# A change to a kernel

A Trainium2 kernel in raw Bass. Each change is traced through the code before it is run; then its result is given, and at the end why.

## The inputs

From the reference program:

~~~python
D_MODEL = 1024
BATCH = 1
SEQ = 256
DEPTH = 2
HEAD_DIM = 64
GROUP_HEADS = 4
GROUP_WIDTH = GROUP_HEADS * HEAD_DIM
N_GROUPS = 4
MIX_WIDTH = N_GROUPS * GROUP_WIDTH
ROPE_THETA = 10000.0
EPS = 1e-6
Q_BLOCK = 128
NEG = -1e30
MLA_Q_RANK = 192
MLA_KV_RANK = 128
MLA_NOPE = 64
MLA_ROPE = 32
MLA_V = 64
MLA_QK = MLA_NOPE + MLA_ROPE
SWA_KV_HEADS = 2
WINDOW = 128
MOBA_BLOCK = 256
MOBA_TOPK = 3
D_FF = 2816
CONV_WIDTH = 3
PLE_DIM = 256
SB_COLS = 3 * GROUP_WIDTH
MLA_COLS = MLA_Q_RANK + MLA_KV_RANK + MLA_ROPE
SWA_COLS = GROUP_WIDTH + 2 * SWA_KV_HEADS * HEAD_DIM
MOBA_COLS = 3 * GROUP_WIDTH
OFF_SB = 0
OFF_MLA = OFF_SB + SB_COLS
OFF_SWA = OFF_MLA + MLA_COLS
OFF_MOBA = OFF_SWA + SWA_COLS
N_IN = OFF_MOBA + MOBA_COLS
kernel_name = 'hybrid_parallel_head_groups_block'
_drawn_inputs = setup_inputs
def setup_inputs(seed: int = 0) -> dict:
    key = jax.random.key(seed)
    ks = jax.random.split(key, 32)
    f32 = jnp.float32
    def nrm(k, shape, fan_in):
        return jax.random.normal(k, shape, f32) * (fan_in ** -0.5)
    def gain(k, shape):
        return 1.0 + 0.05 * jax.random.normal(k, shape, f32)
    L = DEPTH
    return {
        'x': jax.random.normal(ks[0], (BATCH, SEQ, D_MODEL), f32),
        'p': jax.random.normal(ks[1], (DEPTH, BATCH, SEQ, PLE_DIM), f32),
        'positions': jnp.tile(jnp.arange(SEQ, dtype=jnp.int32)[None, :], (BATCH, 1)),
        'attn_norm': gain(ks[2], (L, D_MODEL)),
        'w_in': nrm(ks[3], (L, D_MODEL, N_IN), D_MODEL),
        'mla_q_norm': gain(ks[4], (L, MLA_Q_RANK)),
        'mla_w_uq': nrm(ks[5], (L, MLA_Q_RANK, GROUP_HEADS * MLA_QK), MLA_Q_RANK),
        'mla_kv_norm': gain(ks[6], (L, MLA_KV_RANK)),
        'mla_w_ukv': nrm(ks[7], (L, MLA_KV_RANK, GROUP_HEADS * (MLA_NOPE + MLA_V)), MLA_KV_RANK),
        'mla_q_gain': gain(ks[8], (L, MLA_QK)),
        'mla_k_gain': gain(ks[9], (L, MLA_QK)),
        'swa_q_gain': gain(ks[10], (L, HEAD_DIM)),
        'swa_k_gain': gain(ks[11], (L, HEAD_DIM)),
        'swa_sinks': 0.5 * jax.random.normal(ks[12], (L, GROUP_HEADS), f32),
        'moba_q_gain': gain(ks[13], (L, HEAD_DIM)),
        'moba_k_gain': gain(ks[14], (L, HEAD_DIM)),
        'group_norm': gain(ks[15], (L, MIX_WIDTH)),
        'w_o': nrm(ks[16], (L, MIX_WIDTH, D_MODEL), MIX_WIDTH * 2 * DEPTH),
        'ffn_norm': gain(ks[17], (L, D_MODEL)),
        'w_up': nrm(ks[18], (L, D_MODEL, 2 * D_FF), D_MODEL),
        'conv_w': nrm(ks[19], (L, CONV_WIDTH, 2 * D_FF), CONV_WIDTH),
        'conv_b': 0.01 * jax.random.normal(ks[20], (L, 2 * D_FF), f32),
        'w_down': nrm(ks[21], (L, D_FF, D_MODEL), D_FF * 2 * DEPTH),
        'ple_proj': nrm(ks[22], (L, PLE_DIM, D_MODEL), PLE_DIM * 2 * DEPTH),
        'ple_gate': nrm(ks[23], (L, D_MODEL, D_MODEL), D_MODEL),
    }
def setup_inputs(seed=0):
    import zlib
    import numpy as np
    out = dict(_drawn_inputs(seed))
    spreads = {}
    factors = {'mla_q_norm': 4.667,
     'mla_q_gain': 4.278,
     'mla_k_gain': 4.526,
     'swa_q_gain': 4.066,
     'swa_k_gain': 4.485,
     'swa_sinks': 64.0,
     'moba_q_gain': 4.8,
     'moba_k_gain': 4.567,
     'conv_b': 8.0}
    for name, (base, spread) in spreads.items():
        noise = np.random.default_rng([zlib.crc32(name.encode()), seed]).standard_normal(out[name].shape)
        drawn = base * np.exp(spread * noise) if base else spread * noise
        out[name] = __import__('jax').numpy.asarray(drawn.astype(out[name].dtype))
    for name, factor in factors.items():
        out[name] = (out[name] * factor).astype(out[name].dtype)
    return out
~~~

## The kernel

This version passes the check below. Parts that the changes do not touch are left out, as marked.

~~~python
from contextlib import ExitStack
import numpy as np
import concourse.bass as bass
from concourse import mybir
F32 = mybir.dt.float32
F32R = mybir.dt.float32r
BF16 = mybir.dt.bfloat16
I32 = mybir.dt.int32
ALU = mybir.AluOpType
ACT = mybir.ActivationFunctionType
AX = mybir.AxisListType
P = 128
D = 1024
SEQ = 256
DEPTH = 2
TT = SEQ // P
KT = D // P
H = 4
HD = 64
GW = H * HD
# ... lines 21 to 41 left out
RING = 3
(M_MLA_A, M_MLA_B, M_SB_Q, M_SB_K, M_SB_V, M_MOBA_Q, M_MOBA_K, M_SWA_Q, M_SWA_KV, M_MOBA_V
 ) = range(10)
WIN_PARTS = [(OFF_MLA, MLA_COLS, 0, KT // 2), (OFF_MLA, MLA_COLS, KT // 2, KT // 2),
             (OFF_SB, 256, 0, KT), (OFF_SB + 256, 256, 0, KT), (OFF_SB + 512, 256, 0, KT),
             (OFF_MOBA, 256, 0, KT), (OFF_MOBA + 256, 256, 0, KT),
             (OFF_SWA, 256, 0, KT), (OFF_SWA + 256, 256, 0, KT), (OFF_MOBA + 512, 256, 0, KT)]
WO_ROWS = [(0, 2), (2, 2), (6, 1), (7, 1), (4, 2)]
# ... lines 50 to 56 stand in the diff
U_LOOP = U_FFN + 2 + 3 * (LOOP_FROM - 1)
U_AFTER = U_LOOP + 6 * LOOPS
U_PROJ = U_AFTER
# ... lines 60 to 67 stand in the diff
COLS = ([n * w for _, w, _, n in WIN_PARTS] + [n * D for _, n in WO_ROWS]
        + [SLOT] * (U_GATE - U_FFN) + [n * D for _, n in GATE_ROWS])
assert len(COLS) == UNITS and max(COLS) == SLOT
# ... lines 71 to 77 left out
ST_L = _cols(8)
# ... lines 79 to 89 left out
ST_ALL = _at[0]
# ... lines 91 to 104 stand in the diff
    "x_done": 4, "tables": 1, "sg_landed": 16, "uq_landed": 16, "uq2_landed": 16,
# ... lines 106 to 117 left out
def build(nc, x_in, p_in, positions, w_in, w_uq, w_ukv, norm_gains, small_gains, w_o, w_up,
          conv_rows, w_down, ple_proj, ple_gate, out):
    with ExitStack() as ctx:
        def sb(name, shape, dt=F32):
            return ctx.enter_context(nc.sbuf_tensor(name, shape, dt))
        def sem(name):
            return ctx.enter_context(nc.semaphore(name))
        raw = sb("raw", [P, RING, SLOT])
        wh = sb("wh", [P, RING, SLOT], F32R)
        wl = sb("wl", [P, RING, SLOT], F32R)
        x = sb("x", [P, TT, D])
        hn = sb("hn", [P, TT, D])
        hT = sb("hT", [P, KT, SEQ])
        hT_h = sb("hT_h", [P, KT, SEQ], F32R)
        hT_l = sb("hT_l", [P, KT, SEQ], F32R)
# ... lines 133 to 174 left out
        ps = ctx.enter_context(nc.psum_tensor("ps", [P, 8, 512], F32))
# ... lines 176 to 183 left out
        tmp2 = tmp[:].rearrange("p (t n) -> p t n", t=TT)
# ... lines 185 to 190 stand in the diff
        out_landed = sem("out_landed")
        consts_made = sem("consts_made")
        rope_step, rope_arg, rope_sin = sem("rope_step"), sem("rope_arg"), sem("rope_sin")
        rope_done = sem("rope_done")
        dve_step, pool_step = sem("dve_step"), sem("pool_step")
        F = {name: sem(name) for name in PER_LAYER}
        block = ctx.enter_context(nc.Block())
        def before(layer):
            return {name: layer * count for name, count in PER_LAYER.items()}
        def quarter(i):
            half, t = divmod(i, 2)
            return t, slice(half * 512, (half + 1) * 512)
        def stat(a, n=1):
            return st[:, a:a + n]
        def per_head(ap, width):
# ... lines 206 to 213 stand in the diff
                sp.dma_start(x[:, t, :], x_in[0, t * P:(t + 1) * P, :]).then_inc(x_landed[t], 16)
            for layer in range(DEPTH):
                base = before(layer)
# ... lines 217 to 228 stand in the diff
                    return w[layer][k * P:(k + n) * P, :].rearrange("(k p) n -> p k n", p=P)
                def load_up(s, half, u, turn=0):
                    w = w_up[layer].rearrange("(k p) n -> p k n", p=P)
                    load(w[:, :, bass.ds(s * 256 + half * DFF, 256)], u, turn)
# ... lines 233 to 254 left out
            for i in range(4):
                t, c = quarter(i)
                sp.wait_ge(F["x_done"], 4 * (DEPTH - 1) + i + 1)
                sp.dma_start(out[0, t * P:(t + 1) * P, c], x[:, t, c]).then_inc(out_landed, 16)
            sp.wait_ge(out_landed, 16 * 4)
        @block.gpsimd
        def _(pool):
# ... lines 262 to 264 left out
            for j in range(HD // 2):
                freq = float(np.float32(ROPE_THETA ** (-2.0 * j / HD)))
                last = pool.memset(inv_freq[:, j:j + 1], freq)
            last.then_inc(consts_made, 1)
# ... lines 269 to 286 left out
            for layer in range(DEPTH):
# ... lines 288 to 298 stand in the diff
                                               stat(ST_X + 2, TT), ALU.add))
                    chained(mean(ST_X + 4, TT, D))
# ... lines 301 to 309 left out
                def heads_root(a, kh, rs, n):
                    m = TT * (H + kh)
                    pool.wait_ge(F["sums_ready"], base["sums_ready"] + n)
# ... lines 313 to 317 left out
                def make_tables():
                    for i, c in enumerate((S_SWAQ, S_SWAK, S_MOBAQ, S_MOBAK)):
                        def gain(a, n):
                            return sg[:, a:a + n].unsqueeze(1).broadcast_to([P, TT, n])
                        for o, table, g in (
# ... lines 323 to 325 left out
                            last = pool.tensor_tensor(o, table, g, ALU.mult)
                    last.then_inc(F["tables"], 1)
# ... lines 328 to 331 left out
                pool.wait_ge(F["sums_ready"], base["sums_ready"] + 1)
# ... lines 333 to 335 left out
                pool.wait_ge(F["sums_ready"], base["sums_ready"] + 2)
# ... lines 337 to 360 left out
        def _(act):
# ... lines 362 to 381 left out
            for layer in range(DEPTH):
                base = before(layer)
                def high(u, turn=0):
                    slot, n = u % RING, COLS[u]
                    act.wait_ge(raw_landed[slot],
                                (turn * (6 // RING) + (layer * (UNITS // RING) + u // RING + 1)) * 16)
                    act.wait_ge(w_used, turn * 6 + (layer * UNITS + u + 1))
                    act.activation(wh[:, slot, 0:n], raw[:, slot, 0:n], ACT.Copy
                                   ).then_inc(h_made, 1)
# ... lines 391 to 397 stand in the diff
                def copied(dst, src, ready, n, done, **kw):
                    if ready == "unit":
                        unit_done(act, layer, n)
                    else:
                        act.wait_ge(F[ready], base[ready] + n)
                    act.activation(dst, src, ACT.Copy, **kw).then_inc(F[done], 1)
# ... lines 404 to 427 left out
                def junk(t):
# ... lines 429 to 435 stand in the diff
                    act.wait_ge(F["xT_ready"], base["xT_ready"] + 2 * half + 1)
# ... lines 437 to 442 stand in the diff
                        act.activation(table, tmp[:, a:a + 64].rearrange("p (t n) -> p t n", t=TT),
                                       ACT.Sin).then_inc(rope_sin, 1)
                for t in range(TT):
                    copied(pr[:, 0, t, 0:MLA_COLS], ps[:, t, 0:MLA_COLS], "unit", M_MLA_B,
                           "pr_ready")
                for t in range(TT):
# ... lines 449 to 462 stand in the diff
                              ).then_inc(F["ng_landed"], 16)
                if layer + 1 < DEPTH:
                    act.wait_ge(F["hn_ready"], base["hn_ready"] + 4)
                    act.dma_start(ng[:, 0:D], norm_gains[layer + 1, 0:D].partition_broadcast(P)
# ... lines 467 to 472 left out
                act.wait_ge(F["sums_ready"], base["sums_ready"] + 1)
                act.activation(rot[:, :, 0:H * QK], mq.rearrange("p t h n -> p t (h n)"),
                               ACT.Square).then_inc(F["squared"], 1)
                act.wait_ge(F["conv_T"], base["conv_T"] + 1)
                for t in range(TT):
                    act.activation(
                        tmp[:, t * 256:(t + 1) * 256].rearrange("p (h n) -> p h n", h=H),
# ... lines 480 to 485 stand in the diff
                    act.activation(sb_e[:, c], ps[:, 4 + b, :], ACT.Abs).then_inc(F["sb_abs"], 1)
                for b in range(3):
                    c = slice(b * 512, (b + 1) * 512)
# ... lines 489 to 491 left out
                for b in range(3):
                    c = slice(b * 512, (b + 1) * 512)
# ... lines 494 to 509 stand in the diff
                    act.activation(sb_e[:, c], ps[:, 4 + b, :], ACT.Exp
                                   ).then_inc(F["sb_probs"], 1)
# ... lines 512 to 517 left out
                act.wait_ge(F["pr_ready"], base["pr_ready"] + 6)
# ... lines 519 to 524 stand in the diff
                           "moba_T", 1 + t, "mobaT_ready")
                exps(0, RS_MLA, DENS[0])
                unit_done(act, layer, M_MOBA_V)
# ... lines 528 to 533 stand in the diff
                           ps[:, 2 + t, 0:384].rearrange("p (k n) -> p k n", k=3),
# ... lines 535 to 540 stand in the diff
# ... lines 541 to 548 left out
                high(16)
                act.wait_ge(F["groups_T"], base["groups_T"] + 4)
# ... lines 551 to 557 stand in the diff
                    bank = 4 + 2 * par
                    high(u, turn)
                    high(u + 1, turn)
# ... lines 561 to 582 left out
                with act.Fori(0, LOOPS) as turn:
                    for j in range(2):
# ... lines 585 to 591 stand in the diff
                    t, c = quarter(b)
                    if b < 3:
                        act.wait_ge(F["gate_ready"], base["gate_ready"] + b + 1)
# ... lines 595 to 603 left out
        def _(pe):
            pe.sem_inc(w_used, RING)
            pe.wait_ge(consts_made, 12)
# ... lines 607 to 617 stand in the diff
                    pe.matmul(dst, a_h, b_l, start=False, stop=False, skip_group_check=True)
                    return pe.matmul(dst, a_l, b_h, start=False, stop=stop,
                                     skip_group_check=True)
                def project(u, banks, col, quarters=None):
                    slot, (_, w, k0, n) = unit(u), WIN_PARTS[u]
                    for t in range(TT):
# ... lines 624 to 642 stand in the diff
# ... lines 643 to 648 left out
                        mm.then_inc(F["xT_ready"], 1)
                def wide(u, n, k0, act_h, act_l, first, last, banks=0, name=None, turn=0,
                         split=None, order=range(4), free=None):
                    slot = unit(u, turn)
                    for i, b in enumerate(order):
# ... lines 654 to 656 left out
                        tok = slice(t * P, (t + 1) * P)
                        if split is not None:
                            pe.wait_ge(F["xT_low"], base["xT_low"] + split + max(b + 1, 2))
# ... lines 660 to 668 left out
                def scores(g, q, k, prev_mask, order=PAIRED):
                    def tile_0(heads):
                        for h in heads:
                            o = ps[:, 4, h * P:(h + 1) * P]
                            pe.matmul(o, q(h)[:, 0:P], k(h)[:, 0:P], start=(h == 0), stop=False,
                                      skip_group_check=True)
                            mm = pe.matmul(o, ident_b[:], causal[:], start=False, stop=True,
                                           skip_group_check=True)
# ... lines 677 to 720 left out
# ... lines 721 to 726 stand in the diff
# ... lines 727 to 740 left out
                for t in range(TT):
                    tok = slice(t * P, (t + 1) * P)
# ... lines 743 to 747 left out
                pe.wait_ge(F["pr_ready"], base["pr_ready"] + 2)
# ... lines 749 to 752 left out
                for b in range(2):
                    for j in range(2):
# ... lines 755 to 758 left out
                        mm = pe.matmul(o[:, 0:P], ident_b[:], above[:], start=False, stop=True,
                                       skip_group_check=True)
# ... lines 761 to 782 left out
                pe.wait_ge(F["pr_ready"], base["pr_ready"] + 4)
# ... lines 784 to 786 left out
                pe.wait_ge(F["sb_soft"], base["sb_soft"] + 3)
                for b in range(2):
# ... lines 789 to 797 left out
                    mm.then_inc(F["sb_minus"], 1)
                pe.matmul(ps[:, 6, :], neg_tri[:], sb_sp[:, 1024:1536], start=False, stop=True,
                          skip_group_check=True).then_inc(F["sb_minus"], 1)
                project(M_SWA_KV, (2, 3), 256)
                pe.wait_ge(F["sb_probs"], base["sb_probs"] + 3)
# ... lines 803 to 813 left out
                def group_T(n):
# ... lines 815 to 821 left out
                    mm.then_inc(F["groups_T"], 1)
                def project_out(n, between=None, free=None):
                    k0, m = WO_ROWS[n]
                    last = n == len(WO_ROWS) - 1
                    slot = unit(U_WO + n)
                    for b in range(4):
# ... lines 828 to 830 left out
# ... lines 831 to 840 stand in the diff
# ... lines 841 to 848 left out
                pe.wait_ge(F["pr_ready"], base["pr_ready"] + 6)
                pe.wait_ge(F["v_ready"], base["v_ready"] + 4)
# ... lines 851 to 857 stand in the diff
                pe.wait_ge(F["v_ready"], base["v_ready"] + 6)
                pe.wait_ge(F["swa_qk"], base["swa_qk"] + 1)
                for t in range(TT):
# ... lines 861 to 863 left out
# ... lines 864 to 870 stand in the diff
                       GROUPED)
# ... lines 872 to 878 stand in the diff
# ... lines 879 to 886 left out
                pe.wait_ge(F["mix_ready"], base["mix_ready"] + 4)
# ... lines 888 to 890 left out
                def up(s, par, u, turn=0, first=False):
                    for half in range(2):
                        slot = unit(u + half, turn)
# ... lines 894 to 896 left out
                        for j in range(2):
# ... lines 898 to 904 stand in the diff
                                    k == 0, k == KT - 1)
                        mm.then_inc(w_used, 1)
                def down(s, par, u, first=False, last=False, turn=0):
# ... lines 908 to 921 left out
                pe.wait_ge(F["conv_done"], base["conv_done"] + 4 * (STEPS - 1))
                wide(U_PROJ, 2, 0, pT_h, pT_l, True, True, banks=4, order=(2, 3, 0, 1),
                     free=(2, "conv_done", 4 * STEPS))
                down(STEPS - 1, 0, U_DOWN, last=True)
                x_T(x, 0, ("x_mlp", 0))
# ... lines 927 to 933 stand in the diff
# ... lines 934 to 962 left out
            def rope_tables():
# ... lines 964 to 970 left out
                last.then_inc(rope_done, 1)
                dve.wait_ge(rope_done, 1)
            for layer in range(DEPTH):
# ... lines 974 to 981 left out
                def x_low(n, bank):
                    for k in range(4):
                        half, t = divmod(k, 2)
                        o = (slice(None), slice(4 * half, 4 * half + 4), slice(t * P, (t + 1) * P))
                        dve.wait_ge(F["xT_high"], base["xT_high"] + n + k + 1)
                        tt(hT_l[o], ps[:, bank + k, :].rearrange("p (k n) -> p k n", k=4),
                           hT_h[o].bitcast(F32), ALU.subtract).then_inc(F["xT_low"], 1)
                def rotate(i, c, n):
# ... lines 990 to 993 left out
                    last = tt(r, src, gc[:, i].unsqueeze(2).broadcast_to([P, TT, n, HD]), ALU.mult)
                    for a in range(2):
                        last = tt(o[:, :, :, a * w:(a + 1) * w],
# ... lines 997 to 1000 left out
                def rotated(kh, name):
                    if kh == H:
                        tt(rot[:], rot[:], tmp2, ALU.add).then_inc(F[name], 1)
                        return
                    for t in range(TT):
                        order = [ap[:, t, 0:GW].rearrange("p (a b n) -> p b a n", a=2, b=2)
                                 for ap in (rot, tmp2)]
                        tt(pr[:, 1, t, 0:GW].rearrange("p (b a n) -> p b a n", a=2, b=2),
                           *order, ALU.add)
# ... lines 1010 to 1015 stand in the diff
# ... lines 1016 to 1027 left out
                def row_max(g, rs, order=PAIRED, sinks=None):
                    if g:
                        dve.wait_ge(F["probs_ready"], base["probs_ready"] + 8 * g)
                    for part in range(PARTS):
                        heads = part_heads(order, part)
                        def col(a):
# ... lines 1034 to 1045 left out
                        chained(tt(col(MX), col(MX), col(rs), ALU.mult))
                        chained(tt(col(MX), col(MX), sink, ALU.max))
                        ts(col(NB), col(MX), -1.0, None, ALU.mult
# ... lines 1049 to 1054 stand in the diff
                        dve.tensor_copy(pt[:, PART_COLS[part]], ps[:, PART_BANKS[part], :]
# ... lines 1056 to 1067 left out
                def group_norm(n):
                    dve.wait_ge(F["roots"], base["roots"] + 6 + n)
                    c = GROUP_ORDER[n] * GW
                    for t in range(TT):
                        last = stt(hn[:, t, c:c + GW], hn[:, t, c:c + GW],
                                   stat(ST_G + 4 * n + 2 + t),
                                   ng[:, G_GROUP + c:G_GROUP + c + GW], ALU.mult, ALU.mult)
                    last.then_inc(F["group_done"], 1)
                dve.wait_ge(F["gain_landed"], base["gain_landed"] + 16)
                norm(0)
                for half in range(2):
                    dve.wait_ge(F["xT_ready"], base["xT_ready"] + 2 * half + 2)
# ... lines 1080 to 1085 stand in the diff
                dve.wait_ge(F["sg_landed"], base["sg_landed"] + 16)
                dve.wait_ge(F["squared"], base["squared"] + 2)
                for a, c, w in ((ST_L, 0, QR), (ST_L + 2, QR, KVR), (ST_PE, QR + KVR, PE_DIM)):
                    last = dve.tensor_reduce(stat(a, 2), rot[:, :, c:c + w], AX.X, ALU.add)
                sums_made(last, 1)
                def rope32(o, src, scratch, shape):
# ... lines 1092 to 1098 left out
                    for a in range(2):
                        last = tt(two[(*at, slice(a * 16, a * 16 + 16))],
# ... lines 1101 to 1105 left out
                chained(tt(kp, pr[:, 0, :, QR + KVR:MLA_COLS],
                           sg[:, S_MLAK + NOPE:S_MLAK + QK].unsqueeze(1)
# ... lines 1108 to 1113 stand in the diff
                        v = pr[:, 0, t, c:c + w]
                        last = stt(v, v, stat(ST_L + 4 + 2 * j + t), sg[:, g:g + w], ALU.mult,
                                   ALU.mult)
                    last.then_inc(F["lat_done"], 1)
# ... lines 1118 to 1123 stand in the diff
                                  AX.X, ALU.add)
# ... lines 1125 to 1139 left out
                tt(k8, k8, sg[:, S_MLAK:S_MLAK + NOPE].unsqueeze(1).broadcast_to([P, 8, NOPE]),
                   ALU.mult)
# ... lines 1142 to 1152 stand in the diff
                rotate(2, 0, H)
# ... lines 1154 to 1159 stand in the diff
                                ).then_inc(F["group_out"], 1)
                dve.wait_ge(F["squared"], base["squared"] + 7)
                head_sums(ST_S, 2, tmp2, 4)
                keys_scaled(ST_S, 2, 5)
# ... lines 1164 to 1169 stand in the diff
                probs_out(0)
# ... lines 1171 to 1180 stand in the diff
                dve.wait_ge(F["sink_exp"], base["sink_exp"] + 1)
                chained(tt(stat(DENS[2], 8), stat(DENS[2], 8), stat(SNK, 8), ALU.add))
# ... lines 1183 to 1185 left out
                tt(pT_l[:], ps[:, 4, :].rearrange("p (k n) -> p k n", k=2), pT_h[:].bitcast(F32),
                   ALU.subtract).then_inc(F["pT_low"], 1)
                def add_to_x(name, unit, done):
                    for b in range(4):
# ... lines 1190 to 1194 left out
                        tt(x[:, t, c], x[:, t, c], ps[:, b, :], ALU.add).then_inc(F[done], 1)
# ... lines 1196 to 1202 stand in the diff
                        d = 2 - tap
                        for i in range(4):
# ... lines 1205 to 1207 left out
                            dve.wait_ge(F[before], base[before] + s * 4 + (2 * half + 2 if tap else i + 1))
# ... lines 1209 to 1213 left out
                    tt(g, g, cv[par][:, 2:4, :], ALU.mult).then_inc(F["prod"], 1)
# ... lines 1215 to 1217 left out
                for s in range(LOOP_FROM):
                    mlp(s, s % 2)
                with dve.Fori(0, LOOPS) as turn:
# ... lines 1221 to 1227 stand in the diff
                    unit_done(dve, layer, U_PROJ)
                    tt(hn[:, t, c], ps[:, 4 + b, :], hn[:, t, c], ALU.mult
                       ).then_inc(F["ple_term"], 1)
                    dve.wait_ge(F["ple_term"], base["ple_term"] + b + 1)
                    tt(x[:, t, c], x[:, t, c], hn[:, t, c], ALU.add).then_inc(F["x_done"], 1)
# ... lines 1233 to 1258 left out
~~~

## The check

Each version is built for the chip and then run in the instruction-level simulator with its race detector on. The run must end, and the outputs must be finite and agree with the reference within bounds. A version can fail by a data race, a semaphore race, a deadlock, NaN or inf, wrong values, a read of memory that it has not written, or a refusal by the build. The simulator fills memory that was never written with NaN and refuses most reads of bytes that still belong to an earlier tile.

## Change 1, to the kernel above

~~~diff
--- before.py
+++ after.py
@@ -50,7 +50,10 @@
 GATE_ROWS = [(0, 1), (1, 2), (3, 1), (4, 2), (6, 2)]
 U_WO = len(WIN_PARTS)
 U_FFN = U_WO + len(WO_ROWS)
-WHOLE = U_FFN
+WHOLE = (M_MLA_A, M_MLA_B, U_FFN - 1)
+LOWS = [0]
+for _u in range(U_FFN):
+    LOWS.append(LOWS[-1] + (_u not in WHOLE))
 STEPS = FT // 2
 LOOP_FROM = 3
 LOOPS = (STEPS - LOOP_FROM) // 2
@@ -60,8 +63,7 @@
 U_DOWN = U_PROJ + 1
 U_GATE = U_DOWN + 1
 UNITS = U_GATE + len(GATE_ROWS)
-SPLIT = UNITS - WHOLE
-assert UNITS % RING == 0 and LOOPS * 2 + LOOP_FROM == STEPS and WHOLE % RING == 0
+assert UNITS % RING == 0 and LOOPS * 2 + LOOP_FROM == STEPS
 MAGIC = 1.5 * 2.0 ** 23
 TWO_PI = [6.28125, 0.0019353071693331003, 1.0253691153482577e-11]
 SLOT = 2048
@@ -91,14 +93,14 @@
 GROUP_ORDER = [SB, MLA, MOBA, SWA]
 PER_LAYER = {
     "x_squared": 8, "roots": 10, "hn_ready": 8, "xT_ready": 12, "hT_act": 2, "hT_dve": 2,
-    "xT_high": 8, "xT_low": 8, "pr_ready": 6, "squared": 7, "sums_ready": 4, "ssk_ready": 1,
+    "xT_high": 12, "xT_low": 12, "pr_ready": 6, "squared": 7, "sums_ready": 4, "ssk_ready": 1,
     "lat_done": 2, "lat_T": 2, "cT_ready": 2, "mla_up": 2, "mla_up_ready": 4, "v_ready": 6,
     "mla_qk": 2, "mla_T": 2, "mT_ready": 4, "conv_T": 1, "conv_ready": 1, "moba_qk": 1,
     "moba_T": 2, "mobaT_ready": 2, "swa_qk": 1, "swa_T": 2, "swaT_ready": 2, "sbT_ready": 2,
     "scores_ready": 9, "half_scores": 3, "half_z": 1, "softmax_bias": 9, "sink_arg": 3,
     "sink_exp": 1, "probs_ready": 24, "probs_T": 9, "pt_ready": 9, "pv_ready": 4,
     "group_out": 4, "group_sq": 8, "group_done": 4, "sb_z": 3, "sb_abs": 3, "sb_exp": 3,
-    "sb_log": 3, "sb_soft": 3, "sb_minus": 3, "sb_probs": 3, "groups_T": 4, "mix_ready": 4,
+    "sb_log": 3, "sb_soft": 3, "sb_minus": 3, "sb_probs": 3, "groups_T": 4, "mix_ready": 4, "mix_low": 3,
     "wo_done": 3, "x_mid": 4, "tap2": 4 * STEPS, "tap1": 4 * STEPS, "conv_done": 4 * STEPS,
     "silu": STEPS, "prod": STEPS, "g_high": STEPS, "g_low": STEPS, "p_T": 1, "pT_high": 1,
     "pT_low": 1, "down_done": 3, "x_mlp": 4, "gate_ready": 3, "sigmoid": 4, "ple_term": 4,
@@ -185,6 +187,7 @@
         raw_landed = [sem(f"raw_landed{n}") for n in range(RING)]
         h_made = sem("h_made")
         l_made = sem("l_made")
+        ffn_l_made = sem("ffn_l_made")
         w_used = sem("w_used")
         x_landed = [sem(f"x_landed{t}") for t in range(TT)]
         pos_landed = sem("pos_landed")
@@ -206,8 +209,13 @@
             return ap.unsqueeze(2).broadcast_to([P, ap.shape[1], width])
         def unit_done(eng, layer, u, turn=0):
             eng.wait_ge(w_used, turn * 6 + (layer * UNITS + u + 1 + RING))
-        def split_count(layer, u):
-            return layer * SPLIT + max(u + 1 - WHOLE, 0)
+        def highs(layer, u):
+            return layer * (UNITS - len(WHOLE)) + u + 1 - len(WHOLE) if u >= U_FFN else (
+                layer * (UNITS - len(WHOLE)) + LOWS[u + 1])
+        def lows(layer, u):
+            return layer * LOWS[U_FFN] + LOWS[u + 1]
+        def ffn_lows(layer, u):
+            return layer * (UNITS - U_FFN) + (u + 1 - U_FFN)
         @block.sync
         def _(sp):
             for t in range(TT):
@@ -217,12 +225,14 @@
                 def load(src, u, turn=0):
                     slot, k = u % RING, src.shape[1]
                     before = u - RING
-                    if 0 <= before < WHOLE:
+                    if before in WHOLE:
                         sp.wait_ge(w_used, layer * UNITS + (before + 1 + RING))
-                    elif before >= WHOLE:
-                        sp.wait_ge(l_made, turn * 6 + split_count(layer, before))
+                    elif before >= U_FFN:
+                        sp.wait_ge(ffn_l_made, turn * 6 + ffn_lows(layer, before))
+                    elif before >= 0:
+                        sp.wait_ge(l_made, lows(layer, before))
                     elif layer:
-                        sp.wait_ge(l_made, split_count(layer - 1, before + UNITS))
+                        sp.wait_ge(ffn_l_made, ffn_lows(layer - 1, before + UNITS))
                     sp.dma_start(raw[:, slot, 0:COLS[u]].rearrange("p (k n) -> p k n", k=k),
                                  src).then_inc(raw_landed[slot], 16)
                 def rows(w, k, n):
@@ -288,11 +298,11 @@
                 base = before(layer)
                 def low(u, turn=0):
                     slot, n = u % RING, COLS[u]
-                    pool.wait_ge(h_made, turn * 6 + split_count(layer, u))
+                    pool.wait_ge(h_made, turn * 6 + highs(layer, u))
                     pool.wait_ge(w_used, turn * 6 + (layer * UNITS + u + 1))
                     pool.tensor_tensor(wl[:, slot, 0:n], raw[:, slot, 0:n],
                                        wh[:, slot, 0:n].bitcast(F32), ALU.subtract
-                                       ).then_inc(l_made, 1)
+                                       ).then_inc(ffn_l_made, 1)
                 def x_root(n):
                     pool.wait_ge(F["x_squared"], base["x_squared"] + 4 * n + 4)
                     chained(pool.tensor_tensor(stat(ST_X + 4, TT), stat(ST_X, TT),
@@ -391,7 +401,7 @@
                 def x_high(n, bank):
                     for k in range(4):
                         half, t = divmod(k, 2)
-                        act.wait_ge(F["xT_ready"], base["xT_ready"] + n + 4 + k + 1)
+                        act.wait_ge(F["xT_ready"], base["xT_ready"] + n + k + 1)
                         act.activation(hT_h[:, 4 * half:4 * half + 4, t * P:(t + 1) * P],
                                        ps[:, bank + k, :].rearrange("p (k n) -> p k n", k=4),
                                        ACT.Copy).then_inc(F["xT_high"], 1)
@@ -429,7 +439,7 @@
                     return lat[:, 768 + t * GW:768 + (t + 1) * GW]
                 def group_mix(n):
                     g = GROUP_ORDER[n]
-                    copied(hT[:, 2 * g:2 * g + 2, :],
+                    copied((hT if n == 3 else hT_h)[:, 2 * g:2 * g + 2, :],
                            ps[:, 7, :].rearrange("p (k n) -> p k n", k=2),
                            "groups_T", n + 1, "mix_ready")
                 for half in range(2):
@@ -437,6 +447,8 @@
                     act.activation(hT[:, 4 * half:4 * half + 4, 0:P],
                                    ps[:, 4 + 2 * half, :].rearrange("p (k n) -> p k n", k=4),
                                    ACT.Copy).then_inc(F["hT_act"], 1)
+                x_high(0, 4)
+                high(2)
                 if layer == 0:
                     act.wait_ge(rope_arg, 1)
                     for table, a in ((rope_s[:, :, 32:64], 0), (rope_c[:, :, 0:32], 64)):
@@ -449,14 +461,17 @@
                     act.wait_ge(F["pr_ready"], base["pr_ready"] + t + 1)
                     act.activation(rot[:, t, 0:MLA_COLS], pr[:, 0, t, 0:MLA_COLS], ACT.Square
                                    ).then_inc(F["squared"], 1)
+                high(3)
                 copied(qkT_sb[:, 0:2, :], ps[:, 2, :].rearrange("p (k n) -> p k n", k=2),
                        "unit", M_SB_Q, "sbT_ready", scale=HD ** -0.5)
+                high(4)
                 for t in range(TT):
                     copied(cT[:, :, t * P:(t + 1) * P],
                            ps[:, 4 + t, 0:384].rearrange("p (k n) -> p k n", k=3),
                            "lat_T", 1 + t, "cT_ready")
                 copied(qkT_sb[:, 2:4, :], ps[:, 3, :].rearrange("p (k n) -> p k n", k=2),
                        "unit", M_SB_K, "sbT_ready")
+                high(5)
                 act.dma_start(p_sb[:], p_in[layer, 0].rearrange("(t p) n -> p t n", p=P)
                               ).then_inc(F["p_landed"], 16)
                 act.dma_start(ng[:, D:3 * D], norm_gains[layer, D:3 * D].partition_broadcast(P)
@@ -480,6 +495,8 @@
                         mkv[:, t, :, 0:NOPE], ACT.Square).then_inc(F["squared"], 1)
                 for t in range(TT):
                     copied(v_sb[:, t, :], ps[:, t, 0:256], "unit", M_SB_V, "v_ready")
+                high(6)
+                high(7)
                 for b in range(3):
                     c = slice(b * 512, (b + 1) * 512)
                     act.wait_ge(F["sb_z"], base["sb_z"] + b + 1)
@@ -494,16 +511,19 @@
                     act.wait_ge(F["sb_exp"], base["sb_exp"] + b + 1)
                     act.activation(sb_e[:, c], sb_e[:, c], ACT.Ln, bias=1.0
                                    ).then_inc(F["sb_log"], 1)
+                high(8)
                 for t in range(TT):
                     copied(pr[:, 1, t, :], ps[:, 2 + t, :], "unit", M_MOBA_K, "pr_ready")
                 act.wait_ge(F["pr_ready"], base["pr_ready"] + 4)
                 act.wait_ge(F["sums_ready"], base["sums_ready"] + 2)
                 act.activation(rot[:], pr[:, 1], ACT.Square).then_inc(F["squared"], 1)
+                high(9)
                 for t in range(TT):
                     for a in range(2):
                         copied(mT[0:QK, a, :, t * P:(t + 1) * P],
                                ps[0:QK, a, :].rearrange("p (k n) -> p k n", k=H),
                                "mla_T", 1 + t, "mT_ready")
+                high(10)
                 for b in range(3):
                     c = slice(b * 512, (b + 1) * 512)
                     act.wait_ge(F["sb_minus"], base["sb_minus"] + b + 1)
@@ -519,6 +539,7 @@
                 act.activation(tmp2[:, :, 0:384], pr[:, 1, :, 0:384], ACT.Square
                                ).then_inc(F["squared"], 1)
                 group_squares(0)
+                high(11)
                 for t in range(TT):
                     copied(qkT_moba[:, :, t * P:(t + 1) * P],
                            ps[:, t, :].rearrange("p (k n) -> p k n", k=4),
@@ -528,6 +549,7 @@
                 group_mix(0)
                 for t in range(TT):
                     copied(v_moba[:, t, :], ps[:, 2 + t, 0:256], "unit", M_MOBA_V, "v_ready")
+                high(12)
                 group_squares(1)
                 for t in range(TT):
                     copied(qkT_swa[:, :, t * P:(t + 1) * P],
@@ -535,6 +557,7 @@
                            "swa_T", 1 + t, "swaT_ready")
                 exps(1, RS_MOBA, DENS[1])
                 group_mix(1)
+                high(13)
                 group_squares(2)
                 exps(2, RS_SWA, DENS[2], GROUPED)
                 act.wait_ge(F["sink_arg"], base["sink_arg"] + PARTS)
@@ -551,7 +574,7 @@
                 for i in range(4):
                     act.wait_ge(F["x_mid"], base["x_mid"] + i + 1)
                     x_square(i).then_inc(F["x_squared"], 1)
-                x_high(0, 4)
+                x_high(4, 4)
                 if layer + 1 < DEPTH:
                     load_small(layer + 1)
                 def mlp(s, par, this, u, turn=0):
@@ -585,7 +608,7 @@
                         s = LOOP_FROM + j
                         mlp(turn * 2 + s, s % 2, unit_gate(s), unit_gate(s + 1), turn)
                 high(U_GATE + 1)
-                x_high(4, 0)
+                x_high(8, 0)
                 for n in range(2, len(GATE_ROWS)):
                     high(U_GATE + n)
                 for b in range(4):
@@ -607,11 +630,13 @@
             for layer in range(DEPTH):
                 base = before(layer)
                 def unit(u, turn=0):
-                    if u < WHOLE:
+                    if u in WHOLE:
                         pe.wait_ge(raw_landed[u % RING],
                                    (layer * (UNITS // RING) + u // RING + 1) * 16)
+                    elif u < U_FFN:
+                        pe.wait_ge(l_made, lows(layer, u))
                     else:
-                        pe.wait_ge(l_made, turn * 6 + split_count(layer, u))
+                        pe.wait_ge(ffn_l_made, turn * 6 + ffn_lows(layer, u))
                     return u % RING
                 def split_product(dst, a_h, a_l, b_h, b_l, start, stop):
                     pe.matmul(dst, a_h, b_h, start=start, stop=False, skip_group_check=True)
@@ -624,19 +649,24 @@
                         if quarters is not None:
                             pe.wait_ge(F[("hT_act", "hT_dve")[t]], base[("hT_act", "hT_dve")[t]] + quarters + 1)
                         for i in range(n):
-                            mm = pe.matmul(ps[:, banks[t], col:col + w],
-                                           hT[:, k0 + i, t * P:(t + 1) * P],
-                                           raw[:, slot, i * w:(i + 1) * w], start=k0 + i == 0,
-                                           stop=k0 + i == KT - 1, skip_group_check=True)
+                            k, c, tok = k0 + i, slice(i * w, (i + 1) * w), slice(t * P, (t + 1) * P)
+                            o = ps[:, banks[t], col:col + w]
+                            if u in WHOLE:
+                                mm = pe.matmul(o, hT[:, k, tok], raw[:, slot, c], start=k == 0,
+                                               stop=k == KT - 1, skip_group_check=True)
+                            else:
+                                mm = split_product(o, hT_h[:, k, tok], hT_l[:, k, tok],
+                                                   wh[:, slot, c], wl[:, slot, c], k == 0,
+                                                   k == KT - 1)
                     mm.then_inc(w_used, 1)
                 def project_T(u, bank):
                     slot = unit(u)
                     for j in range(2):
                         for k in range(KT):
-                            c = k * 256 + j * P
-                            mm = pe.matmul(ps[:, bank, j * 256:(j + 1) * 256],
-                                           raw[:, slot, c:c + P], hT[:, k, :], start=k == 0,
-                                           stop=k == KT - 1, skip_group_check=True)
+                            c = slice(k * 256 + j * P, k * 256 + (j + 1) * P)
+                            mm = split_product(ps[:, bank, j * 256:(j + 1) * 256],
+                                               wh[:, slot, c], wl[:, slot, c], hT_h[:, k, :],
+                                               hT_l[:, k, :], k == 0, k == KT - 1)
                     mm.then_inc(w_used, 1)
                 def x_T(src, bank, ready):
                     for k in range(4):
@@ -721,6 +751,7 @@
                 project(M_MLA_A, (0, 1), 0, quarters=0)
                 project(M_MLA_B, (0, 1), 0, quarters=1)
                 pe.wait_ge(F["conv_landed"], base["conv_landed"] + 16)
+                pe.wait_ge(F["xT_low"], base["xT_low"] + 4)
                 project_T(M_SB_Q, 2)
                 for a in range(4):
                     mm = pe.transpose(ps[:, 7, a * 44:a * 44 + 44], conv_raw[:, a, :],
@@ -831,10 +862,16 @@
                         if free and b == free[0]:
                             pe.wait_ge(F[free[1]], base[free[1]] + free[2])
                         for k in range(m):
-                            c = k * D + half * 512
-                            mm = pe.matmul(ps[:, b, :], hT[:, k0 + k, t * P:(t + 1) * P],
-                                           raw[:, slot, c:c + 512], start=n == 0 and k == 0,
-                                           stop=last and k == m - 1, skip_group_check=True)
+                            c = slice(k * D + half * 512, k * D + half * 512 + 512)
+                            tok = slice(t * P, (t + 1) * P)
+                            if last:
+                                mm = pe.matmul(ps[:, b, :], hT[:, k0 + k, tok], raw[:, slot, c],
+                                               start=False, stop=k == m - 1,
+                                               skip_group_check=True)
+                            else:
+                                mm = split_product(ps[:, b, :], hT_h[:, k0 + k, tok],
+                                                   hT_l[:, k0 + k, tok], wh[:, slot, c],
+                                                   wl[:, slot, c], n == 0 and k == 0, False)
                         if last and b < 3:
                             mm.then_inc(F["wo_done"], 1)
                     mm.then_inc(w_used, 1)
@@ -851,7 +888,7 @@
                 project(M_MOBA_V, (2, 3), 0)
                 group_T(0)
                 probs_T(0)
-                pe.wait_ge(F["mix_ready"], base["mix_ready"] + 1)
+                pe.wait_ge(F["mix_low"], base["mix_low"] + 1)
                 pv(0, lambda h, k: mkv[:, k, h, NOPE:], 7)
                 pe.wait_ge(F["mobaT_ready"], base["mobaT_ready"] + 2)
                 scores(1, lambda h: head(qkT_moba, 0, h), lambda h: head(qkT_moba, 2, h), None)
@@ -864,7 +901,7 @@
                     mm.then_inc(F["swa_T"], 1)
                 project_out(0, between=(3, lambda: group_T(1)), free=(2, "swaT_ready", 2))
                 probs_T(1)
-                pe.wait_ge(F["mix_ready"], base["mix_ready"] + 2)
+                pe.wait_ge(F["mix_low"], base["mix_low"] + 2)
                 pv(1, lambda h, k: v_moba[:, k, h * HD:(h + 1) * HD], 7)
                 scores(2, lambda h: qkT_swa[(h // 2) * HD:(h // 2) * HD + HD, h % 2, :],
                        lambda h: qkT_swa[(h // 2) * HD:(h // 2) * HD + HD, 2, :], above,
@@ -872,7 +909,7 @@
                 project_out(1)
                 group_T(2)
                 probs_T(2)
-                pe.wait_ge(F["mix_ready"], base["mix_ready"] + 3)
+                pe.wait_ge(F["mix_low"], base["mix_low"] + 3)
                 pv(2, lambda h, k: v_swa[:, k, (h // 2) * HD:(h // 2 + 1) * HD], 7,
                    GROUPED)
                 project_out(2)
@@ -898,7 +935,7 @@
                             for k in range(KT):
                                 c = slice(k * 256 + j * P, k * 256 + (j + 1) * P)
                                 if first and half == 0 and j == 0 and k % 4 == 0:
-                                    pe.wait_ge(F["xT_low"], base["xT_low"] + 2 + k // 2)
+                                    pe.wait_ge(F["xT_low"], base["xT_low"] + 6 + k // 2)
                                 mm = split_product(
                                     ps[:, 4 + 2 * par + half, j * 256:(j + 1) * 256],
                                     wh[:, slot, c], wl[:, slot, c], hT_h[:, k, :], hT_l[:, k, :],
@@ -927,7 +964,7 @@
                 for n, (k, m) in enumerate(GATE_ROWS):
                     last = n == len(GATE_ROWS) - 1
                     wide(U_GATE + n, m, k, hT_h, hT_l, n == 0, last,
-                         name="gate_ready" if last else None, split=4 if n == 0 else None)
+                         name="gate_ready" if last else None, split=8 if n == 0 else None)
         @block.vector
         def _(dve):
             tt, stt, ts = dve.tensor_tensor, dve.scalar_tensor_tensor, dve.tensor_scalar
@@ -1010,6 +1047,17 @@
                     n = slice(GW, GW + kh * HD)
                     tt(pr[:, 1, :, n], rot[:, :, n], tmp2[:, :, n], ALU.add
                        ).then_inc(F[name], 1)
+                def low(u):
+                    slot, n = u % RING, COLS[u]
+                    dve.wait_ge(h_made, highs(layer, u))
+                    tt(wl[:, slot, 0:n], raw[:, slot, 0:n], wh[:, slot, 0:n].bitcast(F32),
+                       ALU.subtract).then_inc(l_made, 1)
+                def group_low(n):
+                    g = GROUP_ORDER[n]
+                    dve.wait_ge(F["mix_ready"], base["mix_ready"] + n + 1)
+                    tt(hT_l[:, 2 * g:2 * g + 2, :], ps[:, 7, :].rearrange("p (k n) -> p k n", k=2),
+                       hT_h[:, 2 * g:2 * g + 2, :].bitcast(F32), ALU.subtract
+                       ).then_inc(F["mix_low"], 1)
                 def sums_made(ins, k):
                     ins.then_inc(F["sums_ready"], 1)
                     dve.wait_ge(F["sums_ready"], base["sums_ready"] + k)
@@ -1049,6 +1097,7 @@
                            ).then_inc(F["softmax_bias"], 1)
                         tt(col(SNK), sink, col(MX), ALU.subtract).then_inc(F["sink_arg"], 1)
                 def probs_out(g):
+                    group_low(g)
                     dve.wait_ge(F["pv_ready"], base["pv_ready"] + g + 1)
                     for part in range(PARTS):
                         dve.wait_ge(F["probs_T"], base["probs_T"] + PARTS * g + part + 1)
@@ -1080,6 +1129,8 @@
                     dve.tensor_copy(hT[:, 4 * half:4 * half + 4, P:SEQ],
                                     ps[:, 5 + 2 * half, :].rearrange("p (k n) -> p k n", k=4)
                                     ).then_inc(F["hT_dve"], 1)
+                x_low(0, 4)
+                low(2)
                 if layer == 0:
                     rope_angles()
                     rope_tables()
@@ -1108,6 +1159,7 @@
                            .broadcast_to([P, TT, PE_DIM]), ALU.mult))
                 chained(rope32(kpe[:], kp, [tmp[:, 576 + 64 * a:640 + 64 * a].rearrange(
                     "p (t n) -> p t n", t=TT) for a in range(2)], [P, TT]))
+                low(3)
                 dve.wait_ge(F["roots"], base["roots"] + 2)
                 for t in range(TT):
                     for j, (c, w, g) in enumerate(((0, QR, S_QN), (QR, KVR, S_KVN))):
@@ -1118,6 +1170,8 @@
                 dve.wait_ge(F["conv_T"], base["conv_T"] + 1)
                 dve.tensor_copy(conv[:], ps[:, 7, 0:176].rearrange("p (a n) -> p a n", a=4)
                                 ).then_inc(F["conv_ready"], 1)
+                low(4)
+                low(5)
                 dve.wait_ge(F["squared"], base["squared"] + 5)
                 dve.tensor_reduce(stat(ST_M, 8),
                                   rot[:, :, 0:H * QK].rearrange("p t (h n) -> p t h n", n=QK),
@@ -1142,11 +1196,14 @@
                 tt(mk[:, :, :, NOPE:QK], kpe[:].unsqueeze(2).broadcast_to([P, TT, H, PE_DIM]),
                    rk.unsqueeze(3).broadcast_to([P, TT, H, PE_DIM]), ALU.mult
                    ).then_inc(F["mla_qk"], 1)
+                low(6)
+                low(7)
                 for b in range(3):
                     c = slice(b * 512, (b + 1) * 512)
                     dve.wait_ge(F["sb_log"], base["sb_log"] + b + 1)
                     stt(sb_sp[:, c], ps[:, 4 + b, :], 0.0, sb_e[:, c], ALU.max, ALU.add
                         ).then_inc(F["sb_soft"], 1)
+                low(8)
                 dve.wait_ge(F["squared"], base["squared"] + 6)
                 head_sums(ST_B, H, rot, 3)
                 dve.wait_ge(F["tables"], base["tables"] + 1)
@@ -1154,6 +1211,8 @@
                 keys_scaled(ST_B, H, 4)
                 chained(rotate(3, GW, H))
                 rotated(H, "moba_qk")
+                low(9)
+                low(10)
                 dve.wait_ge(F["pv_ready"], base["pv_ready"] + 1)
                 dve.tensor_copy(group_cols(hn, 0),
                                 ps[:, 7, :].rearrange("p (t n) -> p t n", t=TT)
@@ -1164,6 +1223,7 @@
                 dve.wait_ge(F["ng_landed"], base["ng_landed"] + 16)
                 group_norm(0)
                 row_max(0, RS_MLA)
+                low(11)
                 dve.wait_ge(F["moba_T"], base["moba_T"] + 2)
                 rotate(0, 0, H)
                 chained(rotate(1, GW, 2))
@@ -1171,10 +1231,12 @@
                 rotated(2, "swa_qk")
                 divided(1, 7, DENS[0], 2)
                 row_max(1, RS_MOBA)
+                low(12)
                 group_norm(1)
                 probs_out(1)
                 divided(2, 7, DENS[1], 3)
                 row_max(2, RS_SWA, GROUPED, S_SINK)
+                low(13)
                 group_norm(2)
                 probs_out(2)
                 dve.wait_ge(F["probs_ready"], base["probs_ready"] + 24)
@@ -1196,7 +1258,7 @@
                 add_to_x("wo_done", U_FFN - 1, "x_mid")
                 dve.wait_ge(F["x_squared"], base["x_squared"] + 4)
                 norm(1)
-                x_low(0, 4)
+                x_low(4, 4)
                 def mlp(s, par):
                     bank = 4 + 2 * par
                     for tap, name, before in ((1, "tap1", "tap2"), (0, "conv_done", "tap1")):
@@ -1221,7 +1283,7 @@
                     for j in range(2):
                         mlp(turn * 2 + (LOOP_FROM + j), (LOOP_FROM + j) % 2)
                 add_to_x("down_done", U_DOWN, "x_mlp")
-                x_low(4, 0)
+                x_low(8, 0)
                 for b in range(4):
                     t, c = quarter(b)
                     dve.wait_ge(F["sigmoid"], base["sigmoid"] + b + 1)
~~~

### Trace

1. Hunks in order.
- `WHOLE` becomes (0, 1, 14), since `U_FFN` = 10 + 5 = 15. `LOWS` counts the split units below 15, and `SPLIT` goes.
- `PER_LAYER`: `xT_high` and `xT_low` go from 8 to 12, and `mix_low` 3 is new.
- New semaphore `ffn_l_made`; count helpers `highs`, `lows`, `ffn_lows`.
- SP `load` picks its wait by the unit that held the slot.
- Pool `low` increments `ffn_l_made`.
- `x_high` drops its offset of 4. Calls become (0,4), (4,4), (8,0).
- ACT gains `high(2)` to `high(13)`; `group_mix` 0 to 2 writes `hT_h`.
- PE `unit`, `project`, `project_T`, `project_out` take split products; `mix_low` replaces three `mix_ready` waits; `xT_low` offsets shift.
- DVE gains `low(2)` to `low(13)`, `x_low(0, 4)` and `group_low`, called from `probs_out`.

2. Counts. `LOWS`: LOWS[2]=0, LOWS[3]=1, LOWS[14]=12, LOWS[15]=12. `highs(0,2)` = 1, `highs(0,13)` = 12, `highs(0,15)` = 15+1-3 = 13. Layer 1 adds UNITS-3, the number of `high` calls if unit 15's call stands in the lines left out before `high(16)`. `lows` gives 12 per layer, matching twelve DVE calls. `ffn_lows(0,15)` = 1, and in the loop `turn * 6` is added for six FFN units. `l_made` is incremented on DVE only, `ffn_l_made` on Pool only, `h_made` on ACT only, so no two engines can meet one value.

3. Raw slots. Does any load overwrite raw bytes still being read? `load(3)`, `load(4)` and `load(17)` wait `w_used`, because PE reads raw for 0, 1 and 14. `load(5)` waits `l_made` 1, after DVE has read raw slot 2; that DVE op itself waited `h_made`, so ACT's read is covered. `load(16)` waits `l_made` 12 for unit 13. `load(18)` waits `ffn_l_made` 1. Layer 1's `load(0)` waits `ffn_lows(0, UNITS-3)`. Each reader is covered.

4. DVE `low` has no `w_used` wait, unlike Pool's. Can it overwrite `wl` under PE? `low(5)` writes slot 2 and waits `h_made` 4. That increment belongs to `high(5)`, which ran after `act.wait_ge(w_used, ... u + 1)` = 6. With the initial 3, this means units 0 to 2 are finished. The order passes through ACT, so unit 2's matmuls are done. Pool's `low(15)` on slot 0 waits `w_used` 16, so unit 12 is done. `high(5)` overwriting `wh` slot 2 follows unit 2, and PE took unit 2 after `l_made` 1, so DVE's read of `wh` is past as well.

5. First transposes. ACT waits `xT_ready` 1..4 for banks 4..7; `x_low` waits `xT_high` 1..4 on the same banks. PE waits `xT_low` base+4 before `project_T(M_SB_Q, 2)` and before the convolution transposes into bank 7, so neither overtakes those reads. Units 0 and 1 use banks 0 and 1. Later calls count 5..8 and 9..12. `up` waits 6 then 8, and the gate's `split=8` gives 10, 10, 11, 12.

6. Bank sharing between ACT and DVE. DVE's `hT` copies read bank 5 after `xT_ready` 2 and bank 7 after 4. ACT's `x_high` reads the same banks on the same thresholds, and neither waits for the other. Both are reads, so no bytes race, but the Trainium skill's PSUM page counts read against read on one bank as a collision. Does it overlap? ACT reads bank 4, then bank 6 (`xT_ready` 3), then bank 4 again, before bank 5. It reads bank 6 once more before bank 7. DVE goes straight from `norm(0)` to bank 5, then bank 7. ACT thus reaches each bank about two 512-column copies behind DVE. No line orders them; this stays open, with overlap unlikely.

7. Deadlock, first part. `high(2)` needs `w_used` 3, the initial value. DVE reaches `rope_angles` after `low(2)`, and ACT waits `rope_arg` only after `high(2)`. `high(3)` needs unit 0 used, which the MLA copies imply. DVE's `low(3)` precedes `lat_done`; ACT issued `high(3)` before waiting `lat_T`, so no cycle. `high(5)` waits behind `lat_T` and unit 3; DVE gives `lat_done`, `conv_ready` and `low(3)` before `low(5)`. `high(7)` needs unit 4, whose result ACT has just copied. `low(7)` stands before `sb_soft`, and `high(7)` stands before the `sb_z` waits.

8. Middle part. `high(8)` needs unit 5. PE's place for unit 5 is in lines left out; it must precede `pe.wait_ge(F["pr_ready"], base["pr_ready"] + 4)`, and it needs only `l_made` 4. `high(9)` needs unit 6, already copied. `high(10)` needs unit 7, whose issue line is hidden but lies ahead of `project(M_SWA_KV, (2, 3), 256)`; it needs `l_made` 6, set before `sb_soft`. `high(11)` needs unit 8, behind `pr_ready` 6. `low(11)` follows `row_max(0)`, so ACT's `exps(0)` is not starved.

9. Last part. `probs_out(0)` begins with `group_low(0)`, waiting `mix_ready` 1. ACT gives that after MOBA_V (needs `l_made` 8, from `low(9)`) and `group_T(0)`, which needs `group_norm(0)`, already done. PE runs `probs_T(0)` before waiting `mix_low`, and DVE raises `mix_low` before waiting `probs_T`. `high(13)` needs unit 10, which contains `group_T(1)`; that needs `group_norm(1)`, after `low(12)`, whose `high(12)` needs only unit 9. `low(13)` follows `row_max(2)`, fed by `scores(2)`, which PE issues before `project_out(1)`. No cycle appears.

10. Does `group_mix` destroy the normalized input? `hT_h` rows 0 and 1 are overwritten after `unit_done(act, layer, M_MOBA_V)`, the last split projection. `group_low` follows `mix_ready`, and `pv` reuses bank 7 only after `mix_low`. `WO_ROWS` 0 to 3 cover SB, MLA and MOBA in `hT_h`/`hT_l`; rows (4,2), group SWA, remain in `hT` for `last`, after `mix_ready` 4. The group constants are not printed, but the rows agree with that order.

11. Legality and values. `wl`, `hT_l`, `hT_h` are F32R buffers; the new writes come from ACT or DVE, for `hT_l` and `hT_h` as the FFN already does. DVE reads one PSUM operand in `group_low`. Outputs are at most 512 columns. Only the first product carries `start`; MOBA_K's start at column 256 comes once MOBA_Q's group is complete, so cleared bits lose nothing. The last output unit accumulates with `start=False`. Dropping the low-by-low term leaves the same small error as in the FFN.

12. Weighing: counts, slots and waits all close. The riskiest new access is DVE's write of `wl` without `w_used`, closed by the wait inside ACT's `high`. The unordered ACT/DVE reads of banks 5 and 7 are the only remaining doubt, along with hidden PE lines. The forecast is a pass.

Verdict before the run: it passes the check (chance of passing: 77 in 100).

### Result

The version failed with a data race.

~~~text
PsumBankConflict: PSUM bank conflict (core 0): Activation READ(ps) and the earlier DVE READ(ps) both use PSUM bank 5, partitions 0-31, and nothing orders them: the earlier instruction is DVE instruction #5 and engine Activation is only synchronized with DVE instructions through #3.
Prior Instruction I-5046 : DVE TensorCopy wait:S[xT_ready]>=2 out=[dt.float32@hT_set+128:[[2048, 128], [256, 4], [1, 128]]] in=[dt.float32@ps_set+2560:[[4096, 128], [1, 512]]]  update:S[hT_dve]++1
Current Instruction I-718 : ACT Activation wait:S[xT_ready]>=2 out=[dt.float32r@hT_h_set+128:[[2048, 128], [256, 4], [1, 128]]] in=[dt.float32@ps_set+2560:[[4096, 128], [1, 512]], 0, 1, 0] func=ActivationFunctionType.Copy  update:S[xT_high]++1
~~~

## Trying a fix

Step 6 found this fault. The message's DVE instruction #5 is the `hT` copy from bank 5, I-718 is `x_high(0, 4)` at `k` = 1, and both wait only `xT_ready` 2. A repair must order ACT after both `hT_dve` increments, which covers bank 7 too.

~~~diff
--- before.py
+++ after.py
@@ -448,4 +448,5 @@
                                    ps[:, 4 + 2 * half, :].rearrange("p (k n) -> p k n", k=4),
                                    ACT.Copy).then_inc(F["hT_act"], 1)
+                act.wait_ge(F["hT_dve"], base["hT_dve"] + 2)
                 x_high(0, 4)
                 high(2)
~~~

DVE raises `hT_dve` twice per layer, before `x_low(0, 4)` first waits for ACT, so the wait closes banks 5 and 7 without a cycle. The later `x_low` reads already follow `xT_high`. Only DVE increments `hT_dve`, so layer 1's increments follow the counted ones. The remaining risk is a second fault behind the first, in the hidden PE lines or in the new unit counts; the printed counts agree, so a pass is likely. Chance of passing: 84 in 100.

The patched version passed the check.

The run confirms the cause and that no further fault was hidden in this check; the patched version was not run on a chip. The patch cures the fault but adds more order than needed: ACT's reads of banks 4 and 6, and of bank 5 after the first `hT_dve` count, lose their overlap with DVE's copies. "A repair must order ACT after both" is too strong: the read of bank 5 needs only the first count and that of bank 7 the second, and DVE's two copies could instead wait for `xT_high`.

## Why change 1 failed

Two engines on one PSUM bank and quadrant collide, reads against reads included, as the message and the Trainium skill's PSUM page have it. Before the change the first transposes gave ACT banks 4 and 6 and DVE banks 5 and 7, and `x_high(0, 4)` came only with the second transposes. On a chip an overlap raises an error and mostly returns wrong data; whether these two overlap is not run.

The trace in hindsight. Step 6 found the exact pair and wrote "No line orders them". It then left the matter with "this stays open, with overlap unlikely", on an estimate that ACT lags by "about two 512-column copies". That estimate does not decide the case: the check asks for an order, and a timing lag is none. Nor does the lag bind DVE, whose bank 5 read follows `norm(0)` and is tied by no printed wait to ACT's reads of banks 4 to 7.

Step 12 carried the doubt into a forecast of a pass. Its "counts, slots and waits all close" is false, since step 6 had left these two reads without a wait, and the riskiest new access was this read, not DVE's write of `wl`. Two printed waits decided it beforehand: `act.wait_ge(F["xT_ready"], base["xT_ready"] + n + k + 1)` and `dve.wait_ge(F["xT_ready"], base["xT_ready"] + 2 * half + 2)` reach the same values, and the printed ACT lines before them contain no `hT_dve` wait. The counts recomputed in steps 2 to 5 agree with the printed lines, and the patched version passed with them unchanged.

To carry over. When a change lets a second engine read or write a PSUM bank and quadrant that another engine also accesses, find the wait, or the chain of waits, that orders the two accesses, reads against reads included. An estimated delay between them closes nothing.
